# Starting the output projection of the stick-breaking heads inside the attention phase: early weight split, two early products, reordered logits on TensorE, and the matching hand-over in phase 4

A Trainium2 kernel in raw Bass, reviewed for correctness before it was run.

## The reference

~~~python
import jax, jax.numpy as jnp
from jax import lax
import numpy as np
D_MODEL = 1024
BATCH = 1
SEQ = 1024
DEPTH = 1
HEAD_DIM = 64
N_HEADS = D_MODEL // HEAD_DIM
N_SB_HEADS = N_HEADS // 2
N_DSA_HEADS = N_HEADS - N_SB_HEADS
SB_WIDTH = N_SB_HEADS * HEAD_DIM
DSA_WIDTH = N_DSA_HEADS * HEAD_DIM
MIX_WIDTH = SB_WIDTH + DSA_WIDTH
KV_LORA = D_MODEL // 4
N_IDX_HEADS = 4
IDX_DIM = 64
TOPK_MAX = 256
Q_BLOCK = 128
D_FF = -(-8 * D_MODEL // (3 * 256)) * 256
RMS_EPS = 1e-6
IN_SIZES = (SB_WIDTH, SB_WIDTH, SB_WIDTH,
            DSA_WIDTH, KV_LORA,
            N_IDX_HEADS * IDX_DIM, IDX_DIM,
            N_IDX_HEADS)
IN_COLS = sum(IN_SIZES)
kernel_name = "hybrid_stickbreak_dsa_adaln_block"
def _rmsnorm(x, gain):
    xf = x.astype(jnp.float32)
    y = xf * lax.rsqrt(jnp.mean(xf * xf, axis=-1, keepdims=True) + RMS_EPS)
    return (y * gain.astype(jnp.float32)).astype(x.dtype)
def _modulate(h, shift, scale):
    return h * (1.0 + scale[:, None, :]) + shift[:, None, :]
def _alibi_slopes(n):
    return 2.0 ** (-8.0 * jnp.arange(1, n + 1, dtype=jnp.float32) / n)
def _stick_breaking_attention(q, k, v):
    B, S, H, dh = q.shape
    scale = dh ** -0.5
    outs = []
    for i in range(S // Q_BLOCK):
        q0, end = i * Q_BLOCK, (i + 1) * Q_BLOCK
        z = jnp.einsum('bthd,bshd->bhts', q[:, q0:end], k[:, :end]).astype(jnp.float32) * scale
        t_pos = q0 + jnp.arange(Q_BLOCK)[:, None]
        s_pos = jnp.arange(end)[None, :]
        causal = s_pos < t_pos
        log_1m_beta = jnp.where(causal, jax.nn.log_sigmoid(-z), 0.0)
        tail = lax.cumsum(log_1m_beta, axis=3, reverse=True) - log_1m_beta
        A = jnp.where(causal, jnp.exp(jax.nn.log_sigmoid(z) + tail), 0.0)
        outs.append(jnp.einsum('bhts,bshd->bthd', A.astype(v.dtype), v[:, :end]))
    return jnp.concatenate(outs, axis=1)
def _dsa_attention(q, k, v, q_idx, k_idx, w_idx, slopes, topk):
    B, S, H, dh = q.shape
    scale = dh ** -0.5
    idx_q_scale = IDX_DIM ** -0.5
    idx_w_scale = N_IDX_HEADS ** -0.5
    b_idx = jnp.arange(B)[:, None, None]
    s_pos = jnp.arange(S)
    def block(i):
        q0 = i * Q_BLOCK
        qb = lax.dynamic_slice_in_dim(q, q0, Q_BLOCK, axis=1)
        qib = lax.dynamic_slice_in_dim(q_idx, q0, Q_BLOCK, axis=1)
        wib = lax.dynamic_slice_in_dim(w_idx, q0, Q_BLOCK, axis=1)
        t_pos = q0 + jnp.arange(Q_BLOCK)
        causal = s_pos[None, :] <= t_pos[:, None]
        idx_logits = jnp.einsum('bthd,bsd->btsh', qib, k_idx).astype(jnp.float32) * idx_q_scale
        score = jnp.einsum('btsh,bth->bts', jax.nn.relu(idx_logits),
                           wib.astype(jnp.float32) * idx_w_scale)
        score = jnp.where(causal[None], score, -jnp.inf)
        _, sel = lax.top_k(score, topk)
        k_sel = k[b_idx, sel]
        v_sel = v[b_idx, sel]
        valid = sel <= t_pos[None, :, None]
        dist = (t_pos[None, :, None] - sel).astype(jnp.float32)
        logits = jnp.einsum('bthd,btkd->bhtk', qb, k_sel).astype(jnp.float32) * scale
        logits = logits - slopes[None, :, None, None] * dist[:, None]
        logits = jnp.where(valid[:, None], logits, -jnp.inf)
        p = jax.nn.softmax(logits, axis=-1)
        return jnp.einsum('bhtk,btkd->bthd', p.astype(v.dtype), v_sel)
    out = lax.map(block, jnp.arange(S // Q_BLOCK))
    return jnp.moveaxis(out, 0, 1).reshape(B, S, H, dh)
def _hybrid_mixer(h, w_in, kv_gain, w_uk, w_uv, sb_out_gain, dsa_out_gain, w_o, slopes, topk):
    B, S, _ = h.shape
    proj = h @ w_in
    sb_q, sb_k, sb_v, dsa_q, kv_lat, idx_q, idx_k, idx_w = jnp.split(
        proj, np.cumsum(IN_SIZES)[:-1], axis=-1)
    sb_heads = lambda t: t.reshape(B, S, N_SB_HEADS, HEAD_DIM)
    o_sb = _stick_breaking_attention(sb_heads(sb_q), sb_heads(sb_k), sb_heads(sb_v))
    kv = _rmsnorm(kv_lat, kv_gain)
    k_d = kv @ w_uk
    v_d = kv @ w_uv
    o_dsa = _dsa_attention(dsa_q.reshape(B, S, N_DSA_HEADS, HEAD_DIM), k_d, v_d,
                           idx_q.reshape(B, S, N_IDX_HEADS, IDX_DIM), idx_k, idx_w,
                           slopes, topk)
    o = jnp.concatenate([_rmsnorm(o_sb.reshape(B, S, SB_WIDTH), sb_out_gain),
                         _rmsnorm(o_dsa.reshape(B, S, DSA_WIDTH), dsa_out_gain)], axis=-1)
    return o @ w_o
def _swiglu(h, w_gate, w_up, w_down):
    return (jax.nn.silu(h @ w_gate) * (h @ w_up)) @ w_down
def setup_inputs(seed: int = 0) -> dict:
    key = jax.random.key(seed)
    ks = jax.random.split(key, 20)
    nrm = lambda k, shape, s: jax.random.normal(k, shape, jnp.float32) * s
    gain = lambda k, shape: 1.0 + nrm(k, shape, 0.02)
    L, D = DEPTH, D_MODEL
    return {
        "x": nrm(ks[0], (BATCH, SEQ, D), 1.0),
        "c": nrm(ks[1], (BATCH, D), 1.0),
        "w_mod": nrm(ks[2], (L, D, 6 * D), 0.5 * D ** -0.5),
        "b_mod": nrm(ks[3], (L, 6 * D), 0.02),
        "norm1_gain": gain(ks[4], (L, D)),
        "norm2_gain": gain(ks[5], (L, D)),
        "w_in": nrm(ks[6], (L, D, IN_COLS), D ** -0.5),
        "kv_gain": gain(ks[7], (L, KV_LORA)),
        "w_uk": nrm(ks[8], (L, KV_LORA, HEAD_DIM), KV_LORA ** -0.5),
        "w_uv": nrm(ks[9], (L, KV_LORA, HEAD_DIM), KV_LORA ** -0.5),
        "sb_out_gain": gain(ks[10], (L, SB_WIDTH)),
        "dsa_out_gain": gain(ks[11], (L, DSA_WIDTH)),
        "w_o": nrm(ks[12], (L, MIX_WIDTH, D), MIX_WIDTH ** -0.5),
        "w_gate": nrm(ks[13], (L, D, D_FF), D ** -0.5),
        "w_up": nrm(ks[14], (L, D, D_FF), D ** -0.5),
        "w_down": nrm(ks[15], (L, D_FF, D), D_FF ** -0.5),
        "w_mod_final": nrm(ks[16], (D, 2 * D), 0.5 * D ** -0.5),
        "b_mod_final": nrm(ks[17], (2 * D,), 0.02),
        "final_gain": gain(ks[18], (D,)),
    }
def reference(x, c, w_mod, b_mod, norm1_gain, norm2_gain, w_in, kv_gain, w_uk, w_uv,
              sb_out_gain, dsa_out_gain, w_o, w_gate, w_up, w_down,
              w_mod_final, b_mod_final, final_gain):
    S = x.shape[1]
    topk = min(TOPK_MAX, S // 4)
    slopes = _alibi_slopes(N_DSA_HEADS)
    c_act = jax.nn.silu(c)
    for l in range(DEPTH):
        mod = c_act @ w_mod[l] + b_mod[l]
        sh1, sc1, g1, sh2, sc2, g2 = jnp.split(mod, 6, axis=-1)
        h = _modulate(_rmsnorm(x, norm1_gain[l]), sh1, sc1)
        x = x + g1[:, None, :] * _hybrid_mixer(h, w_in[l], kv_gain[l], w_uk[l], w_uv[l],
                                               sb_out_gain[l], dsa_out_gain[l], w_o[l],
                                               slopes, topk)
        h = _modulate(_rmsnorm(x, norm2_gain[l]), sh2, sc2)
        x = x + g2[:, None, :] * _swiglu(h, w_gate[l], w_up[l], w_down[l])
    sh_f, sc_f = jnp.split(c_act @ w_mod_final + b_mod_final, 2, axis=-1)
    return _modulate(_rmsnorm(x, final_gain), sh_f, sc_f)
_drawn_inputs = setup_inputs
def setup_inputs(seed=0):
    import zlib
    import numpy as np
    out = dict(_drawn_inputs(seed))
    spreads = {}
    factors = {'norm2_gain': 8.0,
     'kv_gain': 8.0,
     'sb_out_gain': 23.408,
     'dsa_out_gain': 24.233,
     'final_gain': 8.796,
     'b_mod_final': 2.94}
    for name, (base, spread) in spreads.items():
        noise = np.random.default_rng([zlib.crc32(name.encode()), seed]).standard_normal(out[name].shape)
        drawn = base * np.exp(spread * noise) if base else spread * noise
        out[name] = __import__('jax').numpy.asarray(drawn.astype(out[name].dtype))
    for name, factor in factors.items():
        out[name] = (out[name] * factor).astype(out[name].dtype)
    return out
~~~

## The kernel before

This version passed the check below.

Parts that the change does not touch are left out, as marked.

~~~python
from contextlib import ExitStack
import concourse.bass as bass
from concourse import mybir
F32 = mybir.dt.float32
F32R = mybir.dt.float32r
I32 = mybir.dt.int32
ALU = mybir.AluOpType
ACT = mybir.ActivationFunctionType
AX = mybir.AxisListType
P = 128
SEQ = 1024
D = 1024
NT = SEQ // P
KD = D // P
HD = 64
NH = 8
NPAIR = NH // 2
KV = D // 4
NIH = 4
TOPK = 256
FF = 2816
NM = FF // P
EPS = 1e-6
BIG = 1e30
HALF = SEQ // 2
ZCLAMP = 40.0
C_SBQ, C_SBK, C_SBV, C_DQ, C_LAT = 0, 512, 1024, 1536, 2048
C_IQ = C_LAT + KV
C_IK = C_IQ + NIH * HD
IKW = HD + NIH
NACT = 3
NSEL = 6
R_BMOD, R_N1, R_N2, R_KV, R_SBG, R_DG, R_C, R_BF, R_FG = 0, 48, 56, 64, 66, 70, 74, 82, 98
NROWS = R_FG + KD
MODB = 2
def soff(i):
    return P * (i * (i + 1) // 2)
class Sems:
    def __init__(self, nc):
        self.nc, self.used = nc, []
    def sem(self, name):
        self.used.append(self.nc.alloc_semaphore(name=name))
# ... lines 43 to 49 left out
def sbuf(nc, ctx, name, shape, dt=F32):
    return ctx.enter_context(nc.sbuf_tensor(name, shape, dt))
def psum(nc, ctx, name, shape, dt=F32):
    return ctx.enter_context(nc.psum_tensor(name, shape, dt))
# ... lines 54 to 64 left out
def phase0(nc, k, g, A, base, then):
# ... lines 66 to 75 left out
    NTS = 3
# ... lines 77 to 288 left out
def phase1(nc, k, g, A, scr, before, load_first_head):
    with ExitStack() as ctx:
# ... lines 291 to 310 left out
        NFS = 3
# ... lines 312 to 365 left out
        NF = 2 * MODB
# ... lines 367 to 474 left out
        def scalar(act):
# ... lines 476 to 529 left out
            BT = (3, 2)
            CT = 31 // sum(BT) * 2
# ... lines 532 to 552 left out
            for i in range(NT):
                act.activation(rl[:, 0, P * i:P * i + P], ps_s[:, 1, P * i:P * i + P], ACT.Copy,
                               scale=g.rkv[:, i:i + 1]).then_inc(kvt, 1)
            act.wait_ge(kvt, NT)
            act.activation(g.vd[:, :, 0:HD], rl[:, 0].rearrange("p (b d) -> p b d", b=NT)[:, :, HD:P],
                           ACT.Copy).then_inc(vdc, 1)
            weights_high(act, 0, N1 + 3)
            step(0, 1, False)
            act.wait_ge(ktr, 1)
            act.activation(rl[0:HD, 1], ps_s[0:HD, 0], ACT.Copy).then_inc(kfl, 1)
            for top in (0, HD):
                act.activation(g.kdh[top:top + HD], ps_s[0:HD, 0], ACT.Copy).then_inc(kdh, 1)
            with act.Fori(2, CT, 2) as i:
                for j in range(2):
# ... lines 567 to 578 left out
        def gpsimd(pool):
# ... lines 580 to 608 left out
            pool.wait_ge(kvh, 1)
            pool.tensor_tensor(wkl[:], wks[:], wkh[:].bitcast(F32), ALU.subtract).then_inc(kvl, 1)
            weights_low(pool, 0, N1 + 1)
            e_lo(0, T_LAT + 1, dst=latl[:, 1], high=lath[:, 1])
# ... lines 613 to 618 left out
            pool.wait_ge(kvt, NT)
            pool.tensor_copy(g.vd[:, :, HD:P], rl[:, 0].rearrange("p (b d) -> p b d", b=NT)[:, :, HD:P]).then_inc(vdc, 1)
            weights_low(pool, 0, N1 + 3)
            e_lo(0, N1 + 1)
            pool.wait_ge(kfl, 1)
            pool.wait_ge(kdh, 1)
            pool.tensor_tensor(g.kdl[0:HD], rl[0:HD, 1], g.kdh[0:HD].bitcast(F32), ALU.subtract).then_inc(kdl, 1)
            with pool.Fori(2, NL - 2, 2) as i:
                for j in range(2):
# ... lines 628 to 692 left out
        def vector(dve):
# ... lines 694 to 717 left out
            dve.wait_ge(dgm, NT)
            def counts(at, done, op=ALU.is_ge, cols=range(NT - 2)):
                for i in (c + 2 for c in cols):
                    w = slice(soff(i), soff(i + 1))
# ... lines 722 to 724 left out
            NB = NT - 2
# ... lines 726 to 780 left out
            for i in range(2, NSEL):
                for part in range(6):
                    select_step(dve, i, part, le, eq, cum)
        def select_step(dve, i, part, le, eq, cum):
            w = P * (i + 1)
            s = g.score[:, soff(i):soff(i + 1)]
# ... lines 787 to 848 left out
def attention(nc, k, g, A, scr, p1, base):
    NZ, LEAD, VSTEP = 3, 5, 3
    SBR, SBG, SBP = NH * NT, 2 * NH, NPAIR
# ... lines 852 to 858 left out
    NR, STEPS = len(rows), len(of_step)
    NB, NPB, NA = 3, 2, 4
    KB = 1024
# ... lines 862 to 875 left out
    nm, sm, rs = (at(name, [P, SBR], 44, more=256 * x) for x, name in enumerate(("neg_max", "prob_sum", "prob_rsum")))
    qs = [at("d_q_stack0", [P, SEQ], 64, F32R), at("d_q_stack1", [P, SEQ], 45, F32R)]
    wm = at("wmod_c", [P, 2, HALF], 32)
    prod = at("mod_prod_c", [P, HALF], 36)
    spr = at("rsum_spread", [P, 2, HALF], 51)
    with ExitStack() as ctx:
        z = psum(nc, ctx, "ps_z", [P, NZ, SEQ])
        tr = psum(nc, ctx, "ps_at", [P, HALF])
        o = psum(nc, ctx, "ps_o", [P, HALF])
    loaded = k.sems("sb_loaded", 2)
    v_loaded = k.sem("sb_v_loaded")
    d_loaded = k.sems("d_loaded", 2)
    wo_loaded = k.sem("wo_loaded")
    v_tr = k.sem("sb_v_transposed")
    v_rdy = k.sem("sb_v_ready")
    z_rdy = k.sem("z_ready")
    zr = k.sem("dz_ready")
    btr = k.sem("beta_ready")
    omr = k.sem("one_minus_beta_ready")
# ... lines 895 to 907 left out
    olr = k.sem("oT_lo_ready")
    wml = k.sems("wmc_loaded", 2)
    mpr = k.sem("modc_product")
    mad = k.sem("modc_added")
    rc = k.sem("d_rsum_ready")
    sd = k.sem("rsum_spread_done")
    sc = k.sem("rsum_spread_copied")
    oll = k.sem("oT_lo_last_ready")
    sql = k.sem("o_sq_last_added")
    LASTG = (2 * SBG - 2, 2 * SBG - 1)
    def place(e):
        kind, x = bank[e]
        return z[:, x, HALF:SEQ] if kind == "z" else tr[:]
    def by_act(n):
        gr, b = units[n]
        return b % 2 == (0 if upper(gr) or gr < SBG else 1)
    def copied(n):
        return cpa if by_act(n) else cpd, sum(by_act(m) == by_act(n) for m in range(n + 1))
    def left(n):
        gr, b = units[n]
# ... lines 928 to 936 left out
    NMOD, NMODS = KD * (8 - MODB), 10
# ... lines 938 to 964 left out
    def sync(sp):
# ... lines 966 to 986 left out
        for h in range(NH):
# ... lines 988 to 990 left out
            elif h == 1:
                sp.wait_ge(mul, SBR)
            else:
                sp.wait_ge(zr, NT * (h - 1))
# ... lines 995 to 999 left out
            if h == 0:
                sp.wait_ge(z_rdy, SBR)
                sp.wait_ge(v_tr, NH)
            if h < 4:
                sp.dma_start(g.wo_raw[:, h], A["w_o"][0][P * h:P * h + P, :]).then_inc(wo_loaded, 16)
        for n in range(mods_by(2 * NH - 1), NMOD):
            load_mod(n)
        sp.wait_ge(wo_loaded, 16 * 4)
    def scalar(act):
        act.preload_act_table_set("sigmoid_and_others")
        def betas(r):
            w = P * (rows[r][1] + 1)
            act.wait_ge(z_rdy, r + 1)
            if r >= NB:
                act.wait_ge(mul, r - NB + 1)
            act.activation(bt[:, r % NB, 0:w], z[:, r % NZ, 0:w], ACT.Sigmoid).then_inc(btr, 1)
            act.wait_ge(btr, r + 1)
            act.activation(z[:, r % NZ, 0:w], z[:, r % NZ, 0:w], ACT.Sigmoid, scale=-1.0).then_inc(omr, 1)
        betas(0)
        for r in range(STEPS):
# ... lines 1020 to 1023 left out
            if SBR < r <= NR:
                y = r - 1
                w, gr = P * (rows[y][1] + 1), y // 4
                p, c = a[gr % 2][:, rows[y][1] % 4, 0:w], 4 * (gr - SBG) + rows[y][1] % 4
                act.wait_ge(tt, y - SBR + 1)
                act.activation(p, p, ACT.Exp, scale=-1.0, bias=nm[:, y - SBR:y - SBR + 1],
                               accum_out=sm[:, c:c + 1]).then_inc(ex, 1)
            if values_at(r):
                y = r // (2 * NT)
                for x in range(2):
                    act.wait_ge(v_tr, 2 * y + x + 1)
                    if y >= 2:
                        act.wait_ge(vd, done_by[4 * y - 5])
                    act.activation(vs[:, y % 2, 4 * x:4 * x + 4, :],
                                   place(("v", 2 * y + x)).rearrange("p (b d) -> p b d", b=4),
                                   ACT.Copy).then_inc(v_rdy, 1)
            for n in of_step[r]:
                if not by_act(n):
                    continue
                s = slice(left(n), HALF)
                act.wait_ge(td, n + 1)
                if n >= NA:
                    act.wait_ge(vd, n - NA + 1)
                act.activation(aT[:, n % NA, s], place(("u", n))[:, s], ACT.Copy).then_inc(cpa, 1)
            for gr in spread(r):
                d = gr - SBG
                lanes = slice(HD * (gr // 2 % 2), HD * (gr // 2 % 2) + HD)
                act.wait_ge(sd, d + 1)
                if d >= 4:
                    act.wait_ge(od, gr - 3)
                act.activation(spr[lanes, upper(gr)], place(("s", gr))[lanes], ACT.Copy).then_inc(sc, 1)
            for gr in paired(r, 1):
                stage, pair, G, x, hi, lo = out_parts(gr)
                n = out_index(gr)
                act.wait_ge(od, gr + 1)
                act.activation(hi[:, pair, x], of[:, G], ACT.Copy).then_inc(ohr, 1)
            for gr in squared(r, 1):
                stage, pair, G, x, hi, lo = out_parts(gr)
# ... lines 1062 to 1067 left out
    def gpsimd(pool):
# ... lines 1069 to 1086 left out
        for r in range(STEPS):
            gr = r // 4
            if r < SBR:
                w = P * (rows[r][1] + 1)
                pool.wait_ge(scd, r + 1)
                if gr >= 2:
                    pool.wait_ge(td, done_by[gr - 2])
                pool.tensor_tensor(a[gr % 2][:, rows[r][1] % 4, 0:w], bt[:, r % NB, 0:w],
                                   pb[:, r % NPB, SEQ - w + 1:SEQ + 1], ALU.mult).then_inc(mul, 1)
            for n in mods_at(r):
                added += modulate(n)
            for gr in paired(r, 2):
# ... lines 1099 to 1102 left out
                pool.wait_ge(ohr, n + 1)
                pool.tensor_tensor(lo[:, pair, x], of[:, G], hi[:, pair, x].bitcast(F32), ALU.subtract).then_inc(olr, 1)
            for gr in squared(r, 2):
                stage, pair, G, x, hi, lo = out_parts(gr)
# ... lines 1107 to 1110 left out
    def vector(dve):
        dve.wait_ge(cset, 1 + NPB)
        for r in range(STEPS):
# ... lines 1114 to 1126 left out
            elif r < NR:
                h, i = rows[y]
                w = P * (i + 1)
                if y == 0:
                    dve.wait_ge(mul, SBR)
                    dve.wait_ge(p1.sl, p1.SL_ALL)
                dve.wait_ge(zr, y + 1)
                dve.wait_ge(td, done_by[gr - 2])
                dve.tensor_tensor_reduce(a[gr % 2][:, i % 4, 0:w], z[:, r % NZ, 0:w], g.score[:, soff(i):soff(i + 1)],
                                         g.nslope[:, h:h + 1], 3e38, ALU.add, ALU.min,
                                         nm[:, y:y + 1]).then_inc(tt, 1)
            for n in of_step[r]:
                if by_act(n):
                    continue
                s = slice(left(n), HALF)
                dve.wait_ge(td, n + 1)
                if n >= NA:
                    dve.wait_ge(vd, n - NA + 1)
                dve.tensor_copy(aT[:, n % NA, s], place(("u", n))[:, s]).then_inc(cpd, 1)
            if y >= 5 and r % 4 == 1 and y // 4 <= SBG:
                d = y // 4 - 1
                dve.wait_ge(ex, 4 * d + 4)
                dve.reciprocal(rs[:, 4 * d:4 * d + 4], sm[:, 4 * d:4 * d + 4]).then_inc(rc, 1)
            for gr in ended(r, 1):
                lanes, G = slice(HD * (gr // 2 % 2), HD * (gr // 2 % 2) + HD), upper(gr)
                dve.wait_ge(vd, done_by[gr])
                if gr >= 4:
                    dve.wait_ge(olr, out_index(gr) - 1)
                    dve.wait_ge(sqr, out_index(gr) - 1)
                if gr < SBG:
                    dve.tensor_copy(of[lanes, G], o[lanes]).then_inc(od, 1)
                else:
                    dve.wait_ge(sc, gr - SBG + 1)
                    dve.tensor_tensor(of[lanes, G], o[lanes], spr[lanes, G], ALU.mult).then_inc(od, 1)
            for gr in paired(r, 2):
                if gr in LASTG:
                    stage, pair, G, x, hi, lo = out_parts(gr)
                    dve.wait_ge(ohr, out_index(gr) + 1)
                    dve.tensor_tensor(lo[:, pair, x], of[:, G], hi[:, pair, x].bitcast(F32), ALU.subtract).then_inc(oll, 1)
            for gr in squared(r, 2):
                if gr in LASTG:
                    stage, pair, G, x, hi, lo = out_parts(gr)
                    dve.wait_ge(sqr, out_index(gr) + 1)
                    if gr == LASTG[0]:
                        dve.wait_ge(sqa, squares_added(2 * 2 * SBP - 1) - 1)
                    dve.tensor_tensor(g.sqsum[:, stage, x], g.sqsum[:, stage, x], sq[:], ALU.add).then_inc(sql, 1)
    def tensor(pe):
        def await_freed(e):
# ... lines 1175 to 1179 left out
            elif kind == "s":
                pe.wait_ge(sc, n - SBG + 1)
            else:
                pe.wait_ge(*copied(n))
        def logits(r):
            h, i = rows[r]
            w, j, y, stage = P * (i + 1), h % 2, r - SBR, r // SBR
# ... lines 1187 to 1195 left out
            if r >= NZ:
                if r - NZ < SBR:
                    pe.wait_ge(scd, r - NZ + 1)
                else:
                    pe.wait_ge(tt, y - NZ + 1)
            await_freed(row_follows.get(r))
            block = slice(P * i, P * i + P)
            for c in range(0, w, HALF):
# ... lines 1204 to 1216 left out
        for r in range(NZ - 1):
            logits(r)
        def await_place(r, e):
            await_freed(follows[e])
            if r + NZ - 1 < NR and bank[e] == ("z", (r + NZ - 1) % NZ) and r >= 1:
                if r - 1 < SBR:
                    pe.wait_ge(scd, r)
                else:
                    pe.wait_ge(tt, r - SBR)
        for r in range(STEPS):
            if values_at(r):
                y = r // (2 * NT)
                pe.wait_ge(v_loaded, 32 * (y + 1))
                for x in range(2):
                    await_place(r, ("v", 2 * y + x))
                    for b in range(4):
                        for part in vt:
                            last = pe.matmul(place(("v", 2 * y + x))[:, P * b:P * b + P],
                                             part[:, P * (4 * x + b):P * (4 * x + b) + P], g.identr[:],
                                             start=(part is vt[0]), stop=(part is vt[1]))
                    last.then_inc(v_tr, 1)
            for n in of_step[r]:
                gr, b = units[n]
                await_place(r, ("u", n))
                if gr < SBG:
                    pe.wait_ge(mul, 4 * gr + 4)
                else:
                    pe.wait_ge(ex, 4 * (gr - SBG) + 4)
                for q in range(left(n) // P, 4):
                    last = pe.transpose(place(("u", n))[:, P * q:P * q + P], a[gr % 2][:, q, P * b:P * b + P], g.ident[:])
                last.then_inc(td, 1)
            for n in of_step[r - 1] if r >= 1 else ():
                gr, b = units[n]
                s = slice(left(n), HALF)
                pe.wait_ge(*copied(n))
                if b == 0:
                    if gr < SBG:
                        pe.wait_ge(v_rdy, 2 * (gr // 4) + 2)
                    elif gr == SBG:
                        pe.wait_ge(p1.vdc, 2)
                    if gr >= 1:
                        pe.wait_ge(od, gr)
                v = vs[:, gr // 4 % 2, b] if gr < SBG else g.vd[:, b]
                pe.matmul(o[:, s], v, aT[:, n % NA, s], start=(b == 0), stop=(b == 4 * upper(gr) + 3),
                          skip_group_check=True).then_inc(vd, 1)
            if r + NZ - 1 < NR:
                logits(r + NZ - 1)
            for gr in spread(r):
                d = gr - SBG
                await_freed(follows["s", gr])
                pe.wait_ge(rc, d + 1)
                for b in range(4):
                    last = pe.matmul(place(("s", gr))[:, P * b:P * b + P],
                                     rs[:, 4 * d + b:4 * d + b + 1].to_broadcast([P, P]), g.ident[:],
                                     start=True, stop=True)
                last.then_inc(sd, 1)
    p = Programs(sync, scalar, gpsimd, tensor, vector)
    p.load_head = load_head
    return p
def phase4(nc, ctx, k, g, A, modf, then):
    half = lambda h: slice(HALF * h, HALF * h + HALF)
    NSB, ND4, LEAD = 4, 3, 3
    wh = sbuf(nc, ctx, "wo_hi", [P, KD, D], F32R)
    with ExitStack() as c:
        wl_d = sbuf(nc, c, "wo_lo_d", [P, NPAIR, D], F32R)
    wr_d = sbuf(nc, ctx, "wo_raw_d", [P, NPAIR, D])
# ... lines 1283 to 1288 left out
    fa = nc.alloc_sbuf_tensor_at("mod_acc_final", [P, HALF], F32, offset=g.top - 16 * 1024)
    NFW = 4
    fw = nc.alloc_sbuf_tensor_at("wmod_final", [P, NFW, HALF], F32, offset=g.top - 8 * 1024)
    ps_a, ps_b, ps_m = g.ps[:, 0:NSB], g.ps[:, NSB:NSB + ND4], g.ps[:, NSB + ND4]
    x_loaded = k.sems("x1_loaded", NT)
    wod_loaded = k.sems("wo_d_loaded", NPAIR)
    bias_loaded = k.sem("gate_bias_loaded")
    whr = k.sem("wo_hi_ready")
    wlr = k.sem("wo_lo_ready")
    sqm = k.sem("o_sq_summed")
    colm = k.sem("mod2_summed")
    gsm = k.sem("gates_summed")
    var = k.sem("var_ready")
    rsd = k.sem("rstd_ready")
    mbs = k.sem("mod2_biased")
    gbr = k.sem("gates_ready")
    yam = k.sem("y_sb_summed")
    ybm = k.sem("y_d_summed")
    ysc = k.sem("y_sb_scaled")
# ... lines 1308 to 1314 left out
    fmd = k.sem("mod_final_step")
    fmo = k.sem("mod_final_stored")
    NF, FY = 4 * KD, 8
    STEP_T = {(1, 10): 0, (0, 10): 1, (1, 11): 2, (0, 11): 3, (1, 12): 4, (0, 12): 5, (1, 13): 6, (0, 13): 7}
    AFTER_COPY = {11: (0,), 12: (1, 2), 13: (3, 4), 14: (5, 6), 15: (7,)}
    def final_steps(n):
        return range(NF * n // FY, NF * (n + 1) // FY) if n < FY else ()
    xb = A["x"][0].rearrange("(i p) d -> i p d", p=P)
    NY = 2 * NT
    def w_raw(t):
        return g.wo_raw[:, t] if t < NPAIR else wr_d[:, t - NPAIR]
    def w_lo(t):
        return g.wo_lo[:, t] if t < NPAIR else wl_d[:, t - NPAIR]
    def sync(sp):
        sp.dma_start(g1[:], A["b_mod"][0:1, 2 * D:3 * D].partition_broadcast(P)).then_inc(bias_loaded, 16)
        sp.dma_start(g.g2[:], A["b_mod"][0:1, 5 * D:6 * D].partition_broadcast(P)).then_inc(bias_loaded, 16)
        for t in range(NPAIR):
            sp.dma_start(wr_d[:, t], A["w_o"][0][P * (NPAIR + t):P * (NPAIR + t) + P, :]).then_inc(wod_loaded[t], 16)
        for i in range(NT):
            sp.dma_start(g.x1[:, i], xb[i]).then_inc(x_loaded[i], 16)
        sp.wait_ge(colm, 1)
        def load_final(f):
            c, t = f // KD, f % KD
            if f >= NFW:
                sp.wait_ge(fmd, f - NFW + 1)
            if f >= KD and t == NFW - 1:
                sp.dma_start(modf[:, half(c - 1)], fa[:]).then_inc(fmo, 16)
# ... lines 1342 to 1347 left out
                sp.dma_start(modf[:, half(3)], fa[:]).then_inc(fmo, 16)
            if n == NY - LEAD - 1:
                then.first_raw(sp)
            if n % 2:
                then.spill(sp, n // 2)
    def scalar(act):
        for t in range(KD):
            if t >= NPAIR:
                act.wait_ge(wod_loaded[t - NPAIR], 16)
            c = (R_SBG if t < NPAIR else R_DG) + t % NPAIR
            act.activation(wh[:, t], w_raw(t), ACT.Copy, scale=g.cols[:, c:c + 1]).then_inc(whr, 1)
        def squares(i):
            act.wait_ge(x1r, 2 * i + 2)
            if i >= 1:
                act.wait_ge(s2, i)
            act.activation(g.sqsum[:, 0], g.x1[:, i], ACT.Square, accum_out=g.ss2[:, i:i + 1]).then_inc(s2, 1)
        act.wait_ge(rsd, 1)
        for n in range(NY):
            act.wait_ge(yam, n + 1)
            if n >= 2:
                act.wait_ge(yfr, n - 1)
            act.activation(us[:, n % 2], ps_a[:, n % NSB], ACT.Copy, scale=rc[:, n // 2:n // 2 + 1]).then_inc(ysc, 1)
            if n % 2 and n >= 3:
                squares((n - 3) // 2)
            for t in AFTER_COPY.get(n, ()):
                then.modulate(act, t)
            if n == NY - 2:
                then.first_highs(act, P_A11)
        then.first_highs(act, P_A12)
        for i in range(4, 7):
            then.late_xhat(act, i)
        squares(NT - 1)
    def gpsimd(pool):
        pool.wait_ge(var, 1)
        pool.tensor_tensor(rc[:, 0:NT], rc[:, 0:NT], g.nhalf[:], ALU.pow)
        pool.tensor_tensor(rc[:, NT:2 * NT], rc[:, NT:2 * NT], g.nhalf[:], ALU.pow).then_inc(rsd, 1)
        pool.wait_ge(s2, 4)
        pool.tensor_scalar(g.rstd2[:, 0:4], g.ss2[:, 0:4], 1.0 / D, EPS, ALU.mult, ALU.add).then_inc(v2, 1)
        pool.wait_ge(v2, 1)
        pool.tensor_tensor(g.rstd2[:, 0:4], g.rstd2[:, 0:4], g.nhalf[:, 0:4], ALU.pow).then_inc(rs2, 1)
        def late_rstd(first, last, count):
            pool.wait_ge(s2, last)
            i = slice(first, last)
# ... lines 1391 to 1398 left out
    def tensor(pe):
        def y_sb(n):
            i, c = n // 2, n % 2
            b = slice(P * i, P * i + P)
            if n >= NSB:
                pe.wait_ge(ysc, n - NSB + 1)
            for parts in (("hh", "lh"), ("hl",)):
                for t in range(NPAIR):
                    for part in parts:
                        x = g.osb_lo if part == "lh" else g.osb_hi
                        w = w_lo(t) if part == "hl" else wh[:, t]
                        if n < 2:
                            pe.wait_ge(wlr if part == "hl" else whr, t + 1)
                        m = pe.matmul(ps_a[:, n % NSB], x[:, t, b], w[:, half(c)], start=(t == 0 and part == "hh"),
                                      stop=(t == NPAIR - 1 and part == "hl"))
            m.then_inc(yam, 1)
        def y_d(n):
            i, c = n // 2, n % 2
            b = slice(P * i, P * i + P)
            if n >= ND4:
                pe.wait_ge(yfr, n - ND4 + 1)
            for parts in (("hh", "lh"), ("hl",)):
                for t in range(NPAIR):
                    for part in parts:
                        x = g.od_lo if part == "lh" else g.od_hi
                        w = w_lo(NPAIR + t) if part == "hl" else wh[:, NPAIR + t]
                        if n == 0:
                            pe.wait_ge(wlr if part == "hl" else whr, NPAIR + t + 1)
                        m = pe.matmul(ps_b[:, n % ND4], x[:, t, b], w[:, half(c)], start=(t == 0 and part == "hh"),
                                      stop=(t == NPAIR - 1 and part == "hl"))
# ... lines 1429 to 1436 left out
        def columns():
            pe.wait_ge(var, 1)
            for n in range(2 * KD):
                c = 2 * NT + n
                m = pe.matmul(ps_m[:, c:c + 1], g.macc[2 + n // 4][:, P * (n % 4):P * (n % 4) + P],
                              g.ones[:, 0:1], start=False, stop=True, skip_group_check=True)
            m.then_inc(colm, 1)
        def gates(c, ps):
            pe.matmul(ps, g.ones[:], g.macc[c], start=True, stop=True).then_inc(gsm, 1)
        y_sb(0)
        sums()
        y_sb(1)
        gates(0, ps_b[:, 0])
        gates(1, ps_b[:, 1])
        y_sb(2)
        columns()
        pe.wait_ge(gbr, 2)
        for n in range(NY):
            if n + LEAD < NY:
                y_sb(n + LEAD)
            if (1, n) in STEP_T:
                then.transposes(pe, STEP_T[1, n])
            y_d(n)
            if n == 9:
                pe.wait_ge(gbr, 4)
            if (0, n) in STEP_T:
                then.transposes(pe, STEP_T[0, n])
            if n in (2, 5):
                pe.wait_ge(mbs, 1)
                if n == 5:
                    pe.wait_ge(gbr, 3)
                gates(6 + n // 5, ps_m)
    def vector(dve):
        def w_low(t):
            c = (R_SBG if t < NPAIR else R_DG) + t % NPAIR
            dve.wait_ge(whr, t + 1)
            dve.scalar_tensor_tensor(out=w_lo(t), in0=w_raw(t), scalar=g.cols[:, c:c + 1],
                                     in1=wh[:, t].bitcast(F32), op0=ALU.mult, op1=ALU.subtract).then_inc(wlr, 1)
        def gate(n, x, c, ps):
            dve.wait_ge(gsm, n + 1)
            dve.tensor_tensor(x[:, half(c)], ps, x[:, half(c)], ALU.add).then_inc(gbr, 1)
        def final_step(n):
            c, t = n // KD, n % KD
            dve.wait_ge(fwl[n % NFW], 16 * (n // NFW + 1))
            if t == 0:
                if c:
                    dve.wait_ge(fmo, 16 * c)
# ... lines 1484 to 1491 left out
        dve.wait_ge(sqm, 1)
        dve.tensor_scalar(rc[:], ps_m[:, 0:2 * NT], 1.0 / (NH * HD), EPS, ALU.mult, ALU.add).then_inc(var, 1)
        dve.wait_ge(bias_loaded, 32)
        gate(0, g1, 0, ps_b[:, 0])
# ... lines 1496 to 1499 left out
        for n in range(NY):
            i, c = n // 2, n % 2
            if n == 8:
                for x in range(4):
                    then.early_xhat(dve, x)
            dve.wait_ge(ysc, n + 1)
            dve.wait_ge(ybm, n + 1)
            dve.scalar_tensor_tensor(out=hf[:, n % 2], in0=ps_b[:, n % ND4], scalar=rc[:, NT + i:NT + i + 1],
                                     in1=us[:, n % 2], op0=ALU.mult, op1=ALU.add).then_inc(yfr, 1)
            if n == 1:
                dve.wait_ge(colm, 1)
                dve.tensor_tensor(mb[:], ps_m[:, 2 * NT:2 * NT + 2 * KD], g.cols[:, 24:40], ALU.add).then_inc(mbs, 1)
                dve.wait_ge(mbs, 1)
                dve.tensor_copy(g.b2[:], mb[:, 0:8]).then_inc(mbs, 1)
# ... lines 1514 to 1531 left out
NPOS = 7
SUMS = (P_S1, P_S2, P_S3, P_S4)
LOW_DVE = (P_S1, P_S2)
# ... lines 1535 to 1545 left out
def phase5(nc, k, g, A, out, modf, p4, then):
    NPR = NM // 2
    MATS = 2 * NPR
    LAST = MATS - 1
    J = FfnJobs(MATS)
    NJOBS = len(J.order)
    NPROD, NSLOT, NRAW = 7, 12, 8
    NSTEP = NPROD * NPR
# ... lines 1554 to 1591 left out
    FREED_BY = (P_S1,) * 4 + (P_S2,) * 2 + (P_S3,) * 4 + (P_S4,) * 2
# ... lines 1593 to 1608 left out
    X, Y, Z, V = range(4)
    bank = lambda m, b: ps[:, 4 * (m % 2) + b]
    LOW_ORDER = (P_A11, P_A12, P_S1, P_S2, P_S3, P_S4, P_A22)
# ... lines 1612 to 1614 left out
    act_s = nc.dram_tensor("scr_act_sums", [NPROD, NPR, P, HALF], F32, kind="Internal").ap()
    wd_t = nc.dram_tensor("scr_wd_sums", [4, NPR, P, HALF], F32, kind="Internal").ap()
    x1_s = nc.dram_tensor("scr_x1", [NT, P, D], F32, kind="Internal").ap()
# ... lines 1618 to 1671 left out
    FSUM = B_P5 * NPR + 6
# ... lines 1673 to 1679 left out
    def lows_dve(m, x):
        return J.lows(m, x, True)
    def part(m, x):
        t = 0 if x == P_A11 else 4
        return raw[m % 2][:, t:t + 4, P * (x == P_A22):P * (x == P_A22) + P]
    def entry(q):
        return q % NRAW
    w = [A[n][0].rearrange("(t p) n -> p t n", p=P) for n in ("w_gate", "w_up")]
    def issue_raw(sp, m):
        c = 2 * P * (m // 2)
        sp.dma_start(raw[m % 2][:], w[m % 2][:, :, c:c + 2 * P]).then_inc(raw_loaded[m % 2], 16)
    def first_raw(sp):
        sp.wait_ge(p4.yam, p4.NY)
        issue_raw(sp, 0)
        issue_raw(sp, 1)
    def spill(sp, i):
        sp.wait_ge(p4.x1r, 2 * i + 2)
        sp.dma_start(x1_s[i], g.x1[:, i]).then_inc(x1_out[i // 4], 16)
    def modulate(act, n):
        h, t = n // KD, n % KD
        dst = ((f_b11, f_t4), (f_t3, f_b22))[h][t // 4]
        if n == 0:
            act.wait_ge(p4.fmo, 64)
        act.wait_ge(tr, n + 1)
        act.activation(dst[t % 4 // 2][:, t % 2], ps[:, tbank(n)], ACT.Identity, bias=g.b2[:, t:t + 1],
                       scale=g.a2[:, t:t + 1]).then_inc(hfr, 1)
    def w_hi(act, m, x):
        q = J.at[m, x]
# ... lines 1708 to 1712 left out
        else:
            act.wait_ge(raw_loaded[m % 2], 16 * (m // 2 + 1))
            src = part(m, x)
        act.activation(sh[slot(m, x)][:], src, ACT.Copy).then_inc(whi, 1)
    def w_lo_pool(pool, m, x):
        q = J.at[m, x]
        pool.wait_ge(whi, q + 1)
        src = sf[slot(m, x)][:] if x in SUMS else part(m, x)
        if x == P_S3 or x == P_S4:
            pool.wait_ge(sums, sums_through(m, x))
        pool.tensor_tensor(sl[slot(m, x)][:], src, sh[slot(m, x)][:].bitcast(F32), ALU.subtract).then_inc(wlp, 1)
    def transposes(pe, n):
        h, t = n // KD, n % KD
        pe.wait_ge(xha if h else xhd, 4)
        if h:
            pe.wait_ge(hfr, max(KD, n - 3))
            pe.wait_ge(p4.yfr, p4.NY)
            pe.wait_ge(p4.ysc, p4.NY)
        elif n:
            pe.wait_ge(hfr, n)
# ... lines 1733 to 1736 left out
    def early_xhat(dve, i):
        dve.wait_ge(p4.rs2, 1)
        dve.wait_ge(x1_out[0], 16 * 4)
        dve.tensor_scalar(g.x1[:, i], g.x1[:, i], g.rstd2[:, i:i + 1], None, ALU.mult).then_inc(xhd, 1)
    def late_xhat(act, i):
        act.wait_ge(p4.rs2, {4: 2, 5: 2, 6: 3, 7: 4}[i])
        if i == 4:
            act.wait_ge(p4.ybm, p4.NY)
        act.activation(xh[i // 2 - 2][:, i % 2], g.x1[:, i], ACT.Copy, scale=g.rstd2[:, i:i + 1]).then_inc(xha, 1)
    def split(dve, x, f, pc, full, at_):
        dve.wait_ge(hfr, full)
        dve.tensor_copy(hh[x][pc][:], f[pc][:]).then_inc(hid, 1)
        dve.wait_ge(hid, at_)
        dve.tensor_tensor(hl[x][pc][:], f[pc][:], hh[x][pc][:].bitcast(F32), ALU.subtract).then_inc(lod, 1)
    def sync(sp):
        wd = A["w_down"][0]
# ... lines 1753 to 1807 left out
        for q in range(NRAW, NSTEP):
# ... lines 1809 to 1811 left out
            if q == 2 * NPR + NSLOT:
                sp.wait_ge(u2n, 4)
                sp.wait_ge(p4.fmo, 64)
                sp.dma_start(mfin[:], modf.rearrange("p (c n) -> p c n", c=4)).then_inc(mfl, 16)
                sp.dma_start(brow[:], A["b_mod_final"].unsqueeze(0).partition_broadcast(P)).then_inc(ab_loaded, 16)
# ... lines 1817 to 1821 left out
    def scalar(act):
        def t_hi(x, f, ready, first=False):
            for pc in range(2):
                if ready or first:
                    act.wait_ge(tsm, ready + pc + 1)
                act.activation(hh[x][pc][:], f[pc][:], ACT.Copy).then_inc(hia, 1)
        def copy_p1(m):
            act.wait_ge(done, J.at[m, P_A11] + 1)
            if m >= 2:
                act.wait_ge(u2r, m - 1)
            act.activation(p1[:, m % 2], bank(m, X), ACT.Copy).then_inc(p1r, 1)
        def silu(m, c):
            if c == 0:
# ... lines 1835 to 1841 left out
        def d_hi(q):
# ... lines 1843 to 1845 left out
            else:
                act.wait_ge(done, J.at[LAST, FREED_BY[q]] + 1)
            act.activation(bh[q % NSLOT][:], braw[entry(q)][:], ACT.Copy).then_inc(dhi, 1)
        act.wait_ge(p4.fmd, p4.NF)
        copy_p1(0)
        w_hi(act, 0, P_S1)
# ... lines 1852 to 1913 left out
        for q in range(4, NSTEP):
            d_hi(q)
            if q == NPR + NSLOT - 2:
                act.wait_ge(bdone, NPR)
                for b in range(4):
                    act.activation(p1d[:, b], ps[:, b], ACT.Copy).then_inc(pcd, 1)
        act.wait_ge(abr, 5)
        for i in range(NT):
# ... lines 1922 to 1925 left out
    def gpsimd(pool):
        def wd_sums(n):
            pool.wait_ge(wd_loaded, 16 * n + 16)
            pool.tensor_tensor(wdr[:, 0], wdr[:, 1], wdr[:, 0], ALU.subtract).then_inc(wts, 1)
            pool.wait_ge(wts, 4 * n + 1)
            pool.tensor_tensor(wdr[:, 1], wdr[:, 3], wdr[:, 1], ALU.subtract).then_inc(wts, 1)
            pool.wait_ge(wts, 4 * n + 2)
            pool.tensor_tensor(wdr[:, 3], wdr[:, 3], wdr[:, 0], ALU.subtract).then_inc(wts, 1)
            pool.wait_ge(wts, 4 * n + 3)
            pool.tensor_tensor(wdr[:, 2], wdr[:, 2], wdr[:, 3], ALU.subtract).then_inc(wts, 1)
        def d_lo(q):
            pool.wait_ge(dhi, q + 1)
            pool.tensor_tensor(bl[q % NSLOT][:, 1], braw[entry(q)][:, 1], bh[q % NSLOT][:, 1].bitcast(F32),
                               ALU.subtract).then_inc(dlw, 1)
        for m in range(2):
            w_lo_pool(pool, m, P_A22)
# ... lines 1942 to 1960 left out
    def tensor(pe):
        def product(m, x):
# ... lines 1963 to 2002 left out
            last.then_inc(done, 1)
        pe.wait_ge(p4.ysc, p4.NY)
        product(0, P_A11)
        pe.wait_ge(p4.yfr, p4.NY)
        product(1, P_A11)
        for n in range(KD, KD + 4):
# ... lines 2009 to 2322 left out
def emit(nc, A, out):
    with ExitStack() as ctx:
        k = Sems(nc)
        scr = nc.dram_tensor("scr_qkv", [16, 2, P, SEQ], F32, kind="Internal").ap()
        modf = nc.dram_tensor("scr_mod_final", [P, 2 * D], F32, kind="Internal").ap()
# ... lines 2328 to 2337 left out
        with ExitStack() as co:
            co.enter_context(nc.sbuf_tensor("right_pad", [P, 40], F32, side="right"))
            g.top = nc.sbuf_top
            right = lambda name, shape, dt=F32: co.enter_context(nc.sbuf_tensor(name, shape, dt, side="right"))
            early = right("mod_acc_early", [P, 4, 512])
            g.macc = [early[:, c] for c in range(4)]
            with ExitStack() as c03:
# ... lines 2345 to 2362 left out
                with ExitStack() as c01:
                    g.hTh = sbuf(nc, c01, "hTh", [P, KD, SEQ], F32R)
                    g.hTl = sbuf(nc, c01, "hTl", [P, KD, SEQ], F32R)
                    g.dist = c01.enter_context(nc.sbuf_tensor("dist", [P, SEQ], F32, side="right"))
                    g.tneg_f = c01.enter_context(nc.sbuf_tensor("tneg_f", [P, P], F32, side="right"))
# ... lines 2368 to 2379 left out
                with ExitStack() as c:
                    g.wo_lo = c.enter_context(nc.sbuf_tensor("wo_lo_sb", [P, NPAIR, D], F32R, side="right"))
# ... lines 2382 to 2441 left out
_INS = ["x", "c", "w_mod", "b_mod", "norm1_gain", "norm2_gain", "w_in", "kv_gain", "w_uk", "w_uv", "sb_out_gain",
        "dsa_out_gain", "w_o", "w_gate", "w_up", "w_down", "w_mod_final", "b_mod_final", "final_gain"]
_OUTS = [((1, SEQ, D), "float32")]
def kernel(**inputs):
# ... lines 2446 to 2451 left out
    for name in _INS:
        a = _np.ascontiguousarray(inputs[name])
        arrays[f"in_{name}_dram"] = a
        args[name] = nc.dram_tensor(f"in_{name}_dram", a.shape, _mybir.dt.from_np(a.dtype), kind="ExternalInput").ap()
    out = nc.dram_tensor("out_0_dram", _OUTS[0][0], _mybir.dt.float32, kind="ExternalOutput").ap()
# ... lines 2457 to 2460 left out
~~~

## The change

The change fills idle TensorE time at the tail of attention. It splits the first 512 columns of the stick-breaking half of `w_o` into high and low parts during the sparse heads, and computes output tiles 0 and 2 there (`first_y`) into PSUM banks that the logits no longer need. Phase 4 then reads those two banks directly, splits only the remaining columns, and copies the early high part into `wh` on GpSimd. Logits are also issued before the value matmuls of the previous step, so TensorE does not sit behind PSUM evacuation.

~~~diff
--- before.py
+++ after.py
@@ -881,8 +881,9 @@
     with ExitStack() as ctx:
         z = psum(nc, ctx, "ps_z", [P, NZ, SEQ])
         tr = psum(nc, ctx, "ps_at", [P, HALF])
         o = psum(nc, ctx, "ps_o", [P, HALF])
+    g.woh = at("wo_hi_first", [P, NPAIR, HALF], 56, F32R)
     loaded = k.sems("sb_loaded", 2)
     v_loaded = k.sem("sb_v_loaded")
     d_loaded = k.sems("d_loaded", 2)
     wo_loaded = k.sem("wo_loaded")
@@ -913,9 +914,14 @@
     sd = k.sem("rsum_spread_done")
     sc = k.sem("rsum_spread_copied")
     oll = k.sem("oT_lo_last_ready")
     sql = k.sem("o_sq_last_added")
+    wohr = k.sem("wo_first_hi_ready")
+    wolr = k.sem("wo_first_lo_ready")
+    yf = k.sem("y_first_summed")
     LASTG = (2 * SBG - 2, 2 * SBG - 1)
+    WOR = SBR + 6 * NT
+    FIRSTY = LEAD + NR - 2
     def place(e):
         kind, x = bank[e]
         return z[:, x, HALF:SEQ] if kind == "z" else tr[:]
     def by_act(n):
@@ -1036,8 +1042,14 @@
                         act.wait_ge(vd, done_by[4 * y - 5])
                     act.activation(vs[:, y % 2, 4 * x:4 * x + 4, :],
                                    place(("v", 2 * y + x)).rearrange("p (b d) -> p b d", b=4),
                                    ACT.Copy).then_inc(v_rdy, 1)
+            if 0 <= r - WOR < NPAIR:
+                t = r - WOR
+                act.wait_ge(wo_loaded, 16 * NPAIR)
+                act.wait_ge(vd, done_by[SBG - 1])
+                act.activation(g.woh[:, t], g.wo_raw[:, t, 0:HALF], ACT.Copy,
+                               scale=g.cols[:, R_SBG + t:R_SBG + t + 1]).then_inc(wohr, 1)
             for n in of_step[r]:
                 if not by_act(n):
                     continue
                 s = slice(left(n), HALF)
@@ -1134,8 +1146,14 @@
                 dve.wait_ge(td, done_by[gr - 2])
                 dve.tensor_tensor_reduce(a[gr % 2][:, i % 4, 0:w], z[:, r % NZ, 0:w], g.score[:, soff(i):soff(i + 1)],
                                          g.nslope[:, h:h + 1], 3e38, ALU.add, ALU.min,
                                          nm[:, y:y + 1]).then_inc(tt, 1)
+            if 0 <= r - WOR < NPAIR:
+                t = r - WOR
+                dve.wait_ge(wohr, t + 1)
+                dve.scalar_tensor_tensor(out=g.wo_lo[:, t, 0:HALF], in0=g.wo_raw[:, t, 0:HALF],
+                                         scalar=g.cols[:, R_SBG + t:R_SBG + t + 1], in1=g.woh[:, t].bitcast(F32),
+                                         op0=ALU.mult, op1=ALU.subtract).then_inc(wolr, 1)
             for n in of_step[r]:
                 if by_act(n):
                     continue
                 s = slice(left(n), HALF)
@@ -1222,8 +1240,19 @@
                 if r - 1 < SBR:
                     pe.wait_ge(scd, r)
                 else:
                     pe.wait_ge(tt, r - SBR)
+        g.first_y = [z[:, i, 0:HALF] for i in range(2)]
+        def first_y(i):
+            b = slice(P * i, P * i + P)
+            pe.wait_ge(wolr, NPAIR)
+            pe.wait_ge(tt, SBR)
+            pe.wait_ge(olr, 2 * SBP)
+            for t in range(NPAIR):
+                for x, w in ((g.osb_hi, g.woh), (g.osb_lo, g.woh), (g.osb_hi, g.wo_lo)):
+                    last = pe.matmul(z[:, i, 0:HALF], x[:, t, b], w[:, t, 0:HALF],
+                                     start=(t == 0 and x is g.osb_hi and w is g.woh), stop=(t == NPAIR - 1 and w is g.wo_lo))
+            last.then_inc(yf, 1)
         for r in range(STEPS):
             if values_at(r):
                 y = r // (2 * NT)
                 pe.wait_ge(v_loaded, 32 * (y + 1))
@@ -1244,8 +1273,12 @@
                     pe.wait_ge(ex, 4 * (gr - SBG) + 4)
                 for q in range(left(n) // P, 4):
                     last = pe.transpose(place(("u", n))[:, P * q:P * q + P], a[gr % 2][:, q, P * b:P * b + P], g.ident[:])
                 last.then_inc(td, 1)
+            if r + NZ - 1 < NR:
+                logits(r + NZ - 1)
+            if r == FIRSTY:
+                first_y(0)
             for n in of_step[r - 1] if r >= 1 else ():
                 gr, b = units[n]
                 s = slice(left(n), HALF)
                 pe.wait_ge(*copied(n))
@@ -1258,10 +1291,8 @@
                         pe.wait_ge(od, gr)
                 v = vs[:, gr // 4 % 2, b] if gr < SBG else g.vd[:, b]
                 pe.matmul(o[:, s], v, aT[:, n % NA, s], start=(b == 0), stop=(b == 4 * upper(gr) + 3),
                           skip_group_check=True).then_inc(vd, 1)
-            if r + NZ - 1 < NR:
-                logits(r + NZ - 1)
             for gr in spread(r):
                 d = gr - SBG
                 await_freed(follows["s", gr])
                 pe.wait_ge(rc, d + 1)
@@ -1269,8 +1300,10 @@
                     last = pe.matmul(place(("s", gr))[:, P * b:P * b + P],
                                      rs[:, 4 * d + b:4 * d + b + 1].to_broadcast([P, P]), g.ident[:],
                                      start=True, stop=True)
                 last.then_inc(sd, 1)
+        first_y(1)
+        pe.wait_ge(yf, 2)
     p = Programs(sync, scalar, gpsimd, tensor, vector)
     p.load_head = load_head
     return p
 def phase4(nc, ctx, k, g, A, modf, then):
@@ -1294,8 +1327,9 @@
     wod_loaded = k.sems("wo_d_loaded", NPAIR)
     bias_loaded = k.sem("gate_bias_loaded")
     whr = k.sem("wo_hi_ready")
     wlr = k.sem("wo_lo_ready")
+    whc = k.sem("wo_hi_first_copied")
     sqm = k.sem("o_sq_summed")
     colm = k.sem("mod2_summed")
     gsm = k.sem("gates_summed")
     var = k.sem("var_ready")
@@ -1320,17 +1354,22 @@
     def final_steps(n):
         return range(NF * n // FY, NF * (n + 1) // FY) if n < FY else ()
     xb = A["x"][0].rearrange("(i p) d -> i p d", p=P)
     NY = 2 * NT
+    def columns_left(t):
+        return slice(HALF if t < NPAIR else 0, D)
+    def yam_at(n):
+        return {0: 0, 1: 1, 2: 0}.get(n, n - 1)
     def w_raw(t):
         return g.wo_raw[:, t] if t < NPAIR else wr_d[:, t - NPAIR]
     def w_lo(t):
         return g.wo_lo[:, t] if t < NPAIR else wl_d[:, t - NPAIR]
     def sync(sp):
+        for t in range(NPAIR):
+            sp.dma_start(wr_d[:, t], A["w_o"][0][P * (NPAIR + t):P * (NPAIR + t) + P, :]).then_inc(wod_loaded[t], 16)
+        sp.wait_ge(whc, NPAIR)
         sp.dma_start(g1[:], A["b_mod"][0:1, 2 * D:3 * D].partition_broadcast(P)).then_inc(bias_loaded, 16)
         sp.dma_start(g.g2[:], A["b_mod"][0:1, 5 * D:6 * D].partition_broadcast(P)).then_inc(bias_loaded, 16)
-        for t in range(NPAIR):
-            sp.dma_start(wr_d[:, t], A["w_o"][0][P * (NPAIR + t):P * (NPAIR + t) + P, :]).then_inc(wod_loaded[t], 16)
         for i in range(NT):
             sp.dma_start(g.x1[:, i], xb[i]).then_inc(x_loaded[i], 16)
         sp.wait_ge(colm, 1)
         def load_final(f):
@@ -1353,21 +1392,24 @@
     def scalar(act):
         for t in range(KD):
             if t >= NPAIR:
                 act.wait_ge(wod_loaded[t - NPAIR], 16)
-            c = (R_SBG if t < NPAIR else R_DG) + t % NPAIR
-            act.activation(wh[:, t], w_raw(t), ACT.Copy, scale=g.cols[:, c:c + 1]).then_inc(whr, 1)
+            c, s = (R_SBG if t < NPAIR else R_DG) + t % NPAIR, columns_left(t)
+            act.activation(wh[:, t, s], w_raw(t)[:, s], ACT.Copy, scale=g.cols[:, c:c + 1]).then_inc(whr, 1)
         def squares(i):
             act.wait_ge(x1r, 2 * i + 2)
             if i >= 1:
                 act.wait_ge(s2, i)
             act.activation(g.sqsum[:, 0], g.x1[:, i], ACT.Square, accum_out=g.ss2[:, i:i + 1]).then_inc(s2, 1)
         act.wait_ge(rsd, 1)
         for n in range(NY):
-            act.wait_ge(yam, n + 1)
+            if n == 0:
+                act.wait_ge(whc, NPAIR)
+            if yam_at(n):
+                act.wait_ge(yam, yam_at(n))
             if n >= 2:
                 act.wait_ge(yfr, n - 1)
-            act.activation(us[:, n % 2], ps_a[:, n % NSB], ACT.Copy, scale=rc[:, n // 2:n // 2 + 1]).then_inc(ysc, 1)
+            act.activation(us[:, n % 2], g.first_y[n // 2] if n in (0, 2) else ps_a[:, n % NSB], ACT.Copy, scale=rc[:, n // 2:n // 2 + 1]).then_inc(ysc, 1)
             if n % 2 and n >= 3:
                 squares((n - 3) // 2)
             for t in AFTER_COPY.get(n, ()):
                 then.modulate(act, t)
@@ -1377,8 +1419,10 @@
         for i in range(4, 7):
             then.late_xhat(act, i)
         squares(NT - 1)
     def gpsimd(pool):
+        for t in range(NPAIR):
+            pool.tensor_copy(wh[:, t, 0:HALF], g.woh[:, t]).then_inc(whc, 1)
         pool.wait_ge(var, 1)
         pool.tensor_tensor(rc[:, 0:NT], rc[:, 0:NT], g.nhalf[:], ALU.pow)
         pool.tensor_tensor(rc[:, NT:2 * NT], rc[:, NT:2 * NT], g.nhalf[:], ALU.pow).then_inc(rsd, 1)
         pool.wait_ge(s2, 4)
@@ -1406,10 +1450,12 @@
                 for t in range(NPAIR):
                     for part in parts:
                         x = g.osb_lo if part == "lh" else g.osb_hi
                         w = w_lo(t) if part == "hl" else wh[:, t]
-                        if n < 2:
+                        if n == 1:
                             pe.wait_ge(wlr if part == "hl" else whr, t + 1)
+                        elif n == NSB and part == "hh":
+                            pe.wait_ge(whc, t + 1)
                         m = pe.matmul(ps_a[:, n % NSB], x[:, t, b], w[:, half(c)], start=(t == 0 and part == "hh"),
                                       stop=(t == NPAIR - 1 and part == "hl"))
             m.then_inc(yam, 1)
         def y_d(n):
@@ -1442,14 +1488,12 @@
                               g.ones[:, 0:1], start=False, stop=True, skip_group_check=True)
             m.then_inc(colm, 1)
         def gates(c, ps):
             pe.matmul(ps, g.ones[:], g.macc[c], start=True, stop=True).then_inc(gsm, 1)
-        y_sb(0)
         sums()
         y_sb(1)
         gates(0, ps_b[:, 0])
         gates(1, ps_b[:, 1])
-        y_sb(2)
         columns()
         pe.wait_ge(gbr, 2)
         for n in range(NY):
             if n + LEAD < NY:
@@ -1467,12 +1511,12 @@
                     pe.wait_ge(gbr, 3)
                 gates(6 + n // 5, ps_m)
     def vector(dve):
         def w_low(t):
-            c = (R_SBG if t < NPAIR else R_DG) + t % NPAIR
+            c, s = (R_SBG if t < NPAIR else R_DG) + t % NPAIR, columns_left(t)
             dve.wait_ge(whr, t + 1)
-            dve.scalar_tensor_tensor(out=w_lo(t), in0=w_raw(t), scalar=g.cols[:, c:c + 1],
-                                     in1=wh[:, t].bitcast(F32), op0=ALU.mult, op1=ALU.subtract).then_inc(wlr, 1)
+            dve.scalar_tensor_tensor(out=w_lo(t)[:, s], in0=w_raw(t)[:, s], scalar=g.cols[:, c:c + 1],
+                                     in1=wh[:, t, s].bitcast(F32), op0=ALU.mult, op1=ALU.subtract).then_inc(wlr, 1)
         def gate(n, x, c, ps):
             dve.wait_ge(gsm, n + 1)
             dve.tensor_tensor(x[:, half(c)], ps, x[:, half(c)], ALU.add).then_inc(gbr, 1)
         def final_step(n):
@@ -1688,9 +1732,9 @@
     def issue_raw(sp, m):
         c = 2 * P * (m // 2)
         sp.dma_start(raw[m % 2][:], w[m % 2][:, :, c:c + 2 * P]).then_inc(raw_loaded[m % 2], 16)
     def first_raw(sp):
-        sp.wait_ge(p4.yam, p4.NY)
+        sp.wait_ge(p4.yam, p4.NY - 2)
         issue_raw(sp, 0)
         issue_raw(sp, 1)
     def spill(sp, i):
         sp.wait_ge(p4.x1r, 2 * i + 2)
~~~

## The check

The check is the build for the chip, then a run in the instruction-level simulator with its race detector on. The run must end, and the outputs must be finite and agree with the reference within bounds. The ways it can end:

A. it passes
B. a data race: two accesses to the same memory (SBUF, PSUM or DRAM) that nothing orders, a PSUM bank conflict among them
C. a semaphore race: a wait that different increments can meet, or an increment or clear that is not ordered with a wait and can change what the wait sees
D. deadlock or hang: instructions wait on each other for ever, whether the build finds the cycle, the simulator stops, or the run times out
E. NaN or inf turns up in an output or on the way
F. wrong values: finite, but they differ from the reference by more than the check allows
G. a read of memory that was never written or still holds another tile's data, or an access out of bounds
H. the build refuses the kernel: no space, an operand or instruction that the hardware rules do not allow, or a check of the builder such as low-precision accumulation
I. the chip stops the program with an error

## The review, before the run

**Early weight split.** `g.woh` takes 4·512·4 B = 8 KiB at offset 56, up to `qs[0]` at 64. Known neighbours are clear: `spr` covers 51 to 55 and `qs[1]` 45 to 49. The wait `act.wait_ge(vd, done_by[SBG - 1])` fits an earlier owner `vs`, whose last readers are the stick-breaking value matmuls.
- ACT waits for all 64 counts of `wo_loaded`. The last of those loads follows `zr` ≥ 16, long before step WOR = 112.
- DVE waits `wohr` t+1 before writing `wo_lo`, and TensorE waits `wolr` 4. ACT's `wohr` copy at step 112 needs only DVE's step 111, so there is no cycle.
- The unchanged `wl_d`/`wr_d` pattern suggests that `wo_lo` may alias `wo_raw`. That would be safe, because ACT has read each slice before DVE overwrites it and phase 4's split touches only the other columns.

**`first_y` banks.** `z` covers banks 0–5, `tr` is 6 and `o` is 7. The targets `z[:, 0, 0:HALF]` and `z[:, 1, 0:HALF]` are banks 0 and 2, the banks of `ps_a[:, 0]` and `ps_a[:, 2]`. Unit, value and spread places use only upper halves or `tr`.
- `tt` ≥ 64 covers the last logits reads, and group 31's transposes already depend on it.
- `olr` ≥ 8 covers all stick-breaking low parts, and the high parts through Pool's `ohr` wait.
- Start is set only on t=0 hi·hi and stop only on the last hi·lo. Each bank holds one group, so the clearing of written bits over a whole bank (the Trainium skill, "PSUM — Partial Sum Buffer") hurts no other sum.
- FIRSTY = 5+128−2 = 131, one step before the apparent last unit step, 132. `yf` therefore reaches 2.

**Logits before value matmuls.** `logits(r+2)` needs `scd` ≥ r or `tt` ≥ r−64, both from DVE's step r−1, or a copy of a unit, value or spread placement of step r or earlier.
- A copy of unit n needs values through n−4. With at most two units per step, that unit is in step r−2 or earlier, already issued at TensorE step r−1.
- `ended` at step r comes after DVE's copies of step r.
- The relative order of v, u, logits and s placements is unchanged, so `follows` and `row_follows` still hold.

**Phase 4 counts.** `y_sb` runs for n = 1, 3, 4, …, 15, so `yam` ends at 14. `yam_at` gives 1 for n=1, 2 for n=3 and n−1 after that. `first_raw` waits for 14.
- For n=0 and n=2, ACT has `rsd`, which follows TensorE's `sums()` through `sqm` and `var`. `sums()` follows `pe.wait_ge(yf, 2)`.
- `y_sb(4)` waits `ysc` ≥ 1 before reusing bank 0, and `whc` t+1 before reading the copied columns. `y_sb(1)` and `y_sb(3)` read only the second half.
- `bias_loaded` now depends on `whc`, Pool's first work, so no cycle arises.

**Reuse of `woh` in phase 4.** This deserves the least trust. Pool reads `woh` at the start of phase 4 while new tensors occupy its bytes. Counted from where phase 4's own tensors begin, `wh` is 0–32 and `wr_d` reuses `wl_d` at 32–48, so the unguarded `wr_d` loads likely miss `woh`.
- `g1`, `g.g2` and `x1` are held by `sp.wait_ge(whc, NPAIR)`. `us` is held by ACT's wait; `hf` and `mb` follow `ysc`.
- The unguarded writer is DVE's `rc[:]`, ordered only by `sqm`. If `rc` lay in that 8 KiB, it would race. Four 4 KiB tensors ahead of it would put it at 64, but its placement is not shown.

**Numerics and rules.** The same three split products are summed in fp32. The Pool copy is float32r to float32r of already rounded values. ACT Copy with a per-partition scale and the DVE fused multiply-subtract repeat phase 4's existing forms.

The waits close every visible hazard. What remains is hidden placement.

A 0.69, B 0.13, C 0.02, D 0.05, E 0.01, F 0.03, G 0.02, H 0.05, I 0.00

Forecast: A

## The result

The version passed the check. It also gave the right result on a Trainium2 chip.

## An earlier try

An earlier version of this change read memory that it had not written, or went out of bounds:

~~~text
RuntimeError: Attempt to read data for psum tensor ps_out (id: 8) accessed memory that's potentially conflicting with
  - ps_z (line 53, 
~~~

From that version to this one:

~~~diff
--- before.py
+++ after.py
@@ -1235,18 +1235,19 @@
         for r in range(NZ - 1):
             logits(r)
         def await_place(r, e):
             await_freed(follows[e])
             if r + NZ - 1 < NR and bank[e] == ("z", (r + NZ - 1) % NZ) and r >= 1:
                 if r - 1 < SBR:
                     pe.wait_ge(scd, r)
                 else:
                     pe.wait_ge(tt, r - SBR)
+        g.first_y = [z[:, i, 0:HALF] for i in range(2)]
         def first_y(i):
             b = slice(P * i, P * i + P)
             pe.wait_ge(wolr, NPAIR)
             pe.wait_ge(tt, SBR)
             pe.wait_ge(olr, 2 * SBP)
             for t in range(NPAIR):
                 for x, w in ((g.osb_hi, g.woh), (g.osb_lo, g.woh), (g.osb_hi, g.wo_lo)):
                     last = pe.matmul(z[:, i, 0:HALF], x[:, t, b], w[:, t, 0:HALF],
                                      start=(t == 0 and x is g.osb_hi and w is g.woh), stop=(t == NPAIR - 1 and w is g.wo_lo))
@@ -1401,19 +1402,19 @@
             act.activation(g.sqsum[:, 0], g.x1[:, i], ACT.Square, accum_out=g.ss2[:, i:i + 1]).then_inc(s2, 1)
         act.wait_ge(rsd, 1)
         for n in range(NY):
             if n == 0:
                 act.wait_ge(whc, NPAIR)
             if yam_at(n):
                 act.wait_ge(yam, yam_at(n))
             if n >= 2:
                 act.wait_ge(yfr, n - 1)
-            act.activation(us[:, n % 2], ps_a[:, n % NSB], ACT.Copy, scale=rc[:, n // 2:n // 2 + 1]).then_inc(ysc, 1)
+            act.activation(us[:, n % 2], g.first_y[n // 2] if n in (0, 2) else ps_a[:, n % NSB], ACT.Copy, scale=rc[:, n // 2:n // 2 + 1]).then_inc(ysc, 1)
             if n % 2 and n >= 3:
                 squares((n - 3) // 2)
             for t in AFTER_COPY.get(n, ()):
                 then.modulate(act, t)
             if n == NY - 2:
                 then.first_highs(act, P_A11)
         then.first_highs(act, P_A12)
         for i in range(4, 7):
             then.late_xhat(act, i)
~~~

## Which parts matter

Each of these was run through the same check:

- the change without its part at lines 1366 to 1412 (from `act.wait_ge(yam, n + 1)`) of the kernel before: read memory that it had not written, or went out of bounds ("RuntimeError: Attempt to read data for psum tensor ps_out (id: 8) accessed memory that's potentially conflicting with /   - ps_z (line 53, ")

## Why

The run shows that the whole change holds, in the simulator and on the chip. One place is pinned by failing runs; the others rest on reading the printed lines.

**Reading the early products.** `first_y` writes through the attention tensor: `pe.matmul(z[:, i, 0:HALF], ...)`. Phase 4 keeps its PSUM in `g.ps`, and its `ps_a[:, 0]` and `ps_a[:, 2]` appear to be the same banks under another tensor. The earlier try read them with `ps_a[:, n % NSB]` and was stopped: `Attempt to read data for psum tensor ps_out (id: 8)` on memory conflicting with `ps_z`.

The diff from that try adds only `g.first_y` and its use in the ACT copy. No wait changed, so the fault was the name of the tensor that was read, not a missing order. The run without the part from `act.wait_ge(yam, n + 1)` met the same message. It drops waits and the Pool copy too, so it agrees but isolates less.

**Order of that read.** TensorE ends attention with `first_y(1)` and `pe.wait_ge(yf, 2)`, and `sums()` follows. ACT waits `rsd`, which Pool raises after `var`, which DVE raises after `sqm`. That `sums()` raises `sqm` is in left-out lines. Bank 0 is next written by `y_sb(4)`, which waits `ysc` ≥ 1, and bank 2 by `y_sb(6)`, which waits `ysc` ≥ 3. Those are exactly the copies for n = 0 and n = 2.

**Counts.** `y_sb` now runs for 1 and 3 to 15, so `yam` ends at 14. The `yam_at` values are 1 for tile 1, 2 for tile 3, and 14 for tile 15. `first_raw` waits for `p4.NY - 2` = 14. A wait left at `n + 1` would ask for 16 at the last tile and never be met (not run alone).

**Split columns.** The new code makes the first 512 columns in `g.woh` and `g.wo_lo`; phase 4 makes the rest through `columns_left`. Tiles 1 and 3 use only the second half. Tile 4 is the first to read the copied half of `wh`, and `elif n == NSB and part == "hh"` makes it wait `whc`. The low halves were complete at `wolr` 4. That wait orders TensorE after Pool's copy directly. ACT's own `whc` wait, which comes before the `ysc` 1 that `y_sb(4)` waits for, gives the same order through ACT (no run removes one alone).

**Early banks.** Row logits always use the lower half of a `z` stage, and units use only upper halves or `tr`. `pe.wait_ge(tt, SBR)` asks for all 64 DVE reads of the sparse rows, so no logits are left in banks 0 and 2. `olr` 8 covers the low and, through Pool's own `ohr` wait, the high parts of the stick-breaking output.

**Moved logits.** `logits(r + NZ - 1)` waits for `scd` ≥ r or `tt` ≥ r − 64, which DVE raises in its step r − 1. Its other waits, the one through `row_follows` among them, depend on left-out lines. In code order, what that DVE step needs from TensorE appears to be issued before TensorE's logits of step r. The move therefore closes no visible cycle.

**What is not settled.** The bytes of `rc`, `us` and `hf` against `woh` are in left-out lines. The race detector's silence says that they do not collide unordered, not why. No run isolates the moved logits or the `whc` waits.

## On a chip

The refusal of `ps_out` over `ps_z` concerns which tensor owns the bytes; nothing shown says whether the chip would have misread the same bank through `ps_a`. The page "PSUM — Partial Sum Buffer" of the Trainium skill says that engines meeting in one bank and quadrant make the run complete with an error status and can leave wrong data, so true timing still had to be tried. This version did give the right result on a Trainium2 chip.

## The review in hindsight

The forecast was right. The steps that decided it were the counts ("`yam` ends at 14"), the chain through `rsd` and `sqm`, and `y_sb(4)` waiting `ysc` ≥ 1.

There is one real gap. The review says that the targets are "the banks of `ps_a[:, 0]` and `ps_a[:, 2]`" and, for phase 4's read of them, checks the order. It never asks through which tensor ACT reads them. That is where the earlier try failed, with the printed waits unchanged. The line `g.first_y[n // 2] if n in (0, 2) else ps_a[:, n % NSB]` closes the question, and the review should have named it as the guard against letter G.

The suspicion about `rc` over `woh` was fair, given that its placement is not printed. The pass answers it.

## What to carry to other kernels

When a result is left in PSUM by one phase and read in the next, check the tensor that the read names as well as the order: this simulator refuses a read through a new tensor over bytes that an older tensor wrote, even in a version whose waits are sufficient. When a producer skips some trips of a loop, recount every wait on its semaphore, in other phases too. Check also that the next writer of each bank waits for the reader of the value handed over.
